# A change to a kernel

A Trainium2 kernel in Tile. Each change is traced through the code before it is run; then its result is given, and at the end why.

## The inputs

From the reference program:

~~~python
D_MODEL = 1024
BATCH = 1
SEQ = 512
DEPTH = 1
PLE_DIM = 256
CONV_WIDTH = 1024
CONV_K = 3
N_HEADS = 4
QK_DIM = 1024
V_DIM = 2048
DK = QK_DIM // N_HEADS
DV = V_DIM // N_HEADS
CHUNK = 64
EPS = 1e-6
SPLIT_SIZES = (CONV_WIDTH, CONV_WIDTH, CONV_WIDTH, CONV_WIDTH,
               QK_DIM, QK_DIM, V_DIM, V_DIM, V_DIM, N_HEADS, N_HEADS,
               D_MODEL, D_MODEL)
N_IN = sum(SPLIT_SIZES)
SPLIT_POINTS = tuple(int(s) for s in np.cumsum(SPLIT_SIZES)[:-1])
kernel_name = "hybrid_shortconv_mlstm_gated_merge"
_drawn_inputs = setup_inputs
def setup_inputs(seed: int = 0) -> dict:
    key = jax.random.key(seed)
    ks = jax.random.split(key, 16)
    nrm = jax.random.normal
    f32 = jnp.float32
    x = nrm(ks[0], (BATCH, SEQ, D_MODEL), f32)
    p = nrm(ks[1], (DEPTH, BATCH, SEQ, PLE_DIM), f32)
    g_mix = 1.0 + 0.02 * nrm(ks[2], (DEPTH, D_MODEL), f32)
    w_in = nrm(ks[3], (DEPTH, D_MODEL, N_IN), f32) * D_MODEL ** -0.5
    conv_w = nrm(ks[4], (DEPTH, CONV_K, CONV_WIDTH), f32) * CONV_K ** -0.5
    conv_b = 0.02 * nrm(ks[5], (DEPTH, CONV_WIDTH), f32)
    w_a_out = nrm(ks[6], (DEPTH, CONV_WIDTH, D_MODEL), f32) * CONV_WIDTH ** -0.5
    gb_noise = 0.1 * nrm(ks[7], (DEPTH, 2 * N_HEADS), f32)
    f_offset = jnp.concatenate([jnp.zeros((N_HEADS,), f32), jnp.linspace(3.0, 6.0, N_HEADS, dtype=f32)])
    b_gates = gb_noise + f_offset
    g_head = 1.0 + 0.02 * nrm(ks[8], (DEPTH, V_DIM), f32)
    w_b_out = nrm(ks[9], (DEPTH, V_DIM, D_MODEL), f32) * V_DIM ** -0.5
    w_o = nrm(ks[10], (DEPTH, D_MODEL, D_MODEL), f32) * D_MODEL ** -0.5
    g_ple = 1.0 + 0.02 * nrm(ks[11], (DEPTH, D_MODEL), f32)
    w_ple_gate = nrm(ks[12], (DEPTH, D_MODEL, D_MODEL), f32) * D_MODEL ** -0.5
    w_ple = nrm(ks[13], (DEPTH, PLE_DIM, D_MODEL), f32) * PLE_DIM ** -0.5
    g_final = 1.0 + 0.02 * nrm(ks[14], (D_MODEL,), f32)
    return {"x": x, "p": p, "g_mix": g_mix, "w_in": w_in, "conv_w": conv_w,
            "conv_b": conv_b, "w_a_out": w_a_out, "b_gates": b_gates,
            "g_head": g_head, "w_b_out": w_b_out, "w_o": w_o, "g_ple": g_ple,
            "w_ple_gate": w_ple_gate, "w_ple": w_ple, "g_final": g_final}
def setup_inputs(seed=0):
    import zlib
    import numpy as np
    out = dict(_drawn_inputs(seed))
    spreads = {}
    factors = {'g_mix': 4.185,
     'conv_b': 44.696,
     'g_head': 64.0,
     'g_ple': 64.0,
     'g_final': 8.251,
     'p': 8.0,
     'w_ple_gate': 8.0,
     'w_ple': 8.0}
    for name, (base, spread) in spreads.items():
        noise = np.random.default_rng([zlib.crc32(name.encode()), seed]).standard_normal(out[name].shape)
        drawn = base * np.exp(spread * noise) if base else spread * noise
        out[name] = __import__('jax').numpy.asarray(drawn.astype(out[name].dtype))
    for name, factor in factors.items():
        out[name] = (out[name] * factor).astype(out[name].dtype)
    return out
~~~

## The kernel

This version passes the check below. Parts that the changes do not touch are left out, as marked.

~~~python
from collections import deque
from contextlib import ExitStack
import concourse.bass as bass
import concourse.tile as tile
from concourse import mybir
from concourse.masks import make_identity
from concourse._compat import with_exitstack
F32 = mybir.dt.float32
F32R = mybir.dt.float32r
AF = mybir.ActivationFunctionType
ALU = mybir.AluOpType
P = 128
S = 512
NT = S // P
D = 1024
KT = D // P
PLE = 256
NH = 4
DK = 256
DV = 512
EPS = 1e-6
NEG = -1e30
XA, BA, CA, ZA = 0, 1024, 2048, 3072
Q, K, V, O, ZB = 4096, 5120, 6144, 8192, 10240
IG, GA, GB = 12288, 12296, 13320
HC = 4
HH = HC // 2
CW = 512
NRAW = 4
@with_exitstack
def hybrid_block(ctx, tc, x, p, g_mix, w_in, conv_w, conv_b, w_a_out, b_gates, g_head,
# ... lines 32 to 34 left out
    ET = mybir.EngineType
    ctx.enter_context(tc.manual_schedule(engines={ET.PE, ET.Activation, ET.DVE, ET.Pool}))
    const = ctx.enter_context(tc.tile_pool(name="const", bufs=1))
    wraw = ctx.enter_context(tc.tile_pool(name="wraw", bufs=NRAW))
    wsplit = ctx.enter_context(tc.tile_pool(name="wsplit", bufs=2))
    ps_mm = ctx.enter_context(tc.tile_pool(name="ps_mm", bufs=4, space=bass.MemoryType.PSUM))
    ps_x = ctx.enter_context(tc.tile_pool(name="ps_x", bufs=4, space=bass.MemoryType.PSUM))
    dram = ctx.enter_context(tc.tile_pool(name="dram", bufs=1, space=bass.MemoryType.DRAM))
    def open_pool(name, bufs=1, **kw):
        c = tc.tile_pool(name=name, bufs=bufs, reuse_waits="tile", **kw)
        return c, c.__enter__()
    def close(*cs):
        for c in cs:
            c.__exit__(None, None, None)
# ... lines 49 to 56 left out
    def chunk(view, k0, pieces):
        got, pos = [], 0
        for c, n in pieces:
            got.append((view[:, k0:k0 + HC, c:c + n], slice(0, HC), slice(pos, pos + n)))
            pos += n
        chunks.append(got)
        return len(chunks) - 1
    def block(view, pieces, halves=(0, HC)):
        for k0 in halves:
            operands.append((chunk(view, k0, pieces), []))
    def pair(view, p1, p2, third=None):
        b11, b21, b12, b22 = (chunk(view, k, p) for p, k in ((p1, 0), (p1, HC), (p2, 0), (p2, HC)))
        t3 = [(b12, b22, third)]
        operands.extend([(b11, [(b11, b12, None)]), (b21, [] if third else t3), (b11, [(b11, b22, None)]),
                         (b22, t3 if third else []), (b11, [(b11, b21, None)]), (b12, []), (b11, [])])
# ... lines 72 to 99 left out
    for i, (r, add) in enumerate(operands):
        last_use[r] = i
        for to, _, _ in add:
            last_use[to] = i
    state = {"raw": 0, "split": 0, "use": 0}
    raws, splits, pieces, active, fresh = {}, {}, deque(), [], []
    def load_raw(between=None):
        i = state["raw"]
        state["raw"] += 1
        raws[i] = wraw.tile([P, HC, CW], F32, name=f"wraw{i}", tag="wraw")
        for src, ks, cs in chunks[i]:
            nc.sync.dma_start(raws[i][:, ks, cs], src)
            if between:
                between = between()
    def load_free():
        while state["raw"] < len(chunks) and len(raws) < NRAW:
            load_raw()
    def split_tiles(i, h):
        parts = [wsplit.tile([P, HH, CW], F32R, name=f"w{u}{i}{h}", tag=f"w{u}{h}", align_bytes=256)
                 for u in ("hi", "lo")]
        splits.setdefault(i, []).append(parts)
        return raws[operands[i][0]][:, HH * h:HH * h + HH, :], *parts
    def split_half(i, h, e_lo=None):
        t, hi, lo = split_tiles(i, h)
        act.activation(hi, t, AF.Copy)
        (e_lo or dve).tensor_tensor(lo, t, hi.bitcast(F32), ALU.subtract)
        ks = slice(HH * h, HH * h + HH)
        for to, c, eng in operands[i][1]:
            if eng is not None:
                eng.tensor_tensor(raws[to][:, ks, :], raws[to][:, ks, :], raws[c][:, ks, :], ALU.add)
            for src, _, cs in chunks[c] if eng is None else ():
                nc.gpsimd.dma_start(raws[to][:, ks, cs], src[:, ks, :], accum_op=ALU.add)
        if h == 1:
            done(i)
    def done(i):
        for c in [c for c in raws if last_use[c] == i]:
            del raws[c]
        load_free()
    def queue_split():
        i = state["split"]
        if i < len(operands):
            state["split"] = i + 1
            pieces.extend((i, h) for h in range(2))
    def next_operand(follow=True):
        i = state["use"]
        state["use"] += 1
        while pieces:
            split_half(*pieces.popleft())
        if follow:
            queue_split()
        got = splits.pop(i)
        return [[got[kt // HH][u][:, kt % HH, :] for kt in range(HC)] for u in range(2)]
    def tick():
        new = [g for g in fresh if not next(g, True)]
        fresh.clear()
        if pieces:
            split_half(*pieces.popleft())
        active[:] = [g for g in active if not next(g, True)] + new
    def step(*some):
        tick()
        fresh.extend(g for g in some if g is not None)
    def drain():
        while active or fresh:
            tick()
    def mm3(ps, a, b, first, last, **kw):
        pe.matmul(ps, lhsT=a[0], rhs=b[0], start=first, stop=False, **kw)
        pe.matmul(ps, lhsT=a[0], rhs=b[1], start=False, stop=False, **kw)
        pe.matmul(ps, lhsT=a[1], rhs=b[0], start=False, stop=last, **kw)
    def cut(hi, lo, src, scale=None):
        if scale is None:
            act.activation(hi, src, AF.Copy)
            dve.tensor_tensor(lo, src, hi.bitcast(F32), ALU.subtract)
        else:
            act.activation(hi, src, AF.Copy, scale=scale)
            dve.scalar_tensor_tensor(lo, src, scale, hi.bitcast(F32), ALU.mult, ALU.subtract)
    def newton(e, a, r):
        dve.tensor_tensor(e, a, r, ALU.mult)
        dve.tensor_tensor(e, e, r, ALU.mult)
        dve.tensor_scalar(e, e, -0.5, 1.5, ALU.mult, ALU.add)
    ident = const.tile([P, P], F32, name="ident")
    make_identity(nc, ident)
    cmask = const.tile([P, P], F32, name="cmask")
# ... lines 182 to 184 left out
    mhalf = const.tile([P, NT], F32, name="mhalf")
    pool.memset(mhalf, -0.5)
    ones = const.tile([P, 1], F32, name="ones")
    dve.memset(ones, 1.0)
    nmr = const.tile([64, S], F32R, name="nmr", align_bytes=256)
    pool.memset(nmr.bitcast(F32), 0.0)
    sel = const.tile([64, NH, P], F32R, name="sel", align_bytes=256)
    pool.memset(sel.bitcast(F32), 0.0)
    ple_d = dram.tile([P, NT, D], F32, name="ple_d")
    yt_d = [dram.tile([P, 2, HC, H2], F32, name=f"yt_d{h}") for h in range(NH)]
    qk_d = dram.tile([P, 4, S], F32, name="qk_d")
    sg_d = [dram.tile([P, NT, CW], F32, name=f"sg_d{g}") for g in range(4)]
    z_d = {h: dram.tile([P, NT, DV], F32, name=f"z_d{h}") for h in (1, 3)}
    hn_ctx, hnp = open_pool("hn", side="right")
    hn_hi = hnp.tile([P, KT, S], F32R, name="hn_hi", align_bytes=256)
    hn_lo = hnp.tile([P, KT, S], F32R, name="hn_lo", align_bytes=256)
    hn = (hn_hi, hn_lo)
    hs_ctx, hsp = open_pool("hs", side="right")
    hs = {i: [hsp.tile([P, HC, H2], F32R, name=f"hs{i}{u}", align_bytes=256) for u in range(2)] for i in (1, 0, 3, 2)}
    tp_ctx, tp = open_pool("temps")
    def temp(tag, name=None, dt=F32):
        return tp.tile([P, S], dt, name=name or tag, tag=tag, bufs={"c": 3}.get(tag, 2))
    order = ["ma", "mb"]
    def bank(m, tag=None):
        return ps_mm.tile([P, S], F32, name="mm", tag=tag or order[m // 2], bufs=2)
    def block_fm(post=None):
        pss = [None] * 4
        for c in range(2):
            w = next_operand()
            for m in range(4):
                if c == 0:
                    pss[m] = bank(m)
                for kt in range(HC):
                    mm3(pss[m], [u[kt][:, m * P:(m + 1) * P] for u in w], [u[:, c * HC + kt, :] for u in hn],
                        c == 0 and kt == 0, c == 1 and kt == HC - 1)
                step(post(m, pss[m]) if c == 1 else None)
    def block_tm(lhs, post):
        pss = [None] * NT
        for c, (parts, k0) in enumerate(lhs):
            w = next_operand()
            for t in range(NT):
                if c == 0:
                    pss[t] = bank(t)
                for kt in range(HC):
                    mm3(pss[t], [u[:, k0 + kt, t * P:(t + 1) * P] for u in parts], [u[kt] for u in w],
                        c == 0 and kt == 0, c == len(lhs) - 1 and kt == HC - 1)
                step(post(t, pss[t]) if c == len(lhs) - 1 else None)
    def strassen(lhs, sink, fm=False, groups=1, place=None):
        acc, bb, cc, sn, sv = ([None, None] for _ in range(5))
        def product(j, banks, tag, task):
            for g in range(groups):
                w = next_operand()
                x = lhs[j * groups + g]
                for i in range(2):
                    if tag and g == 0:
                        banks[i] = bank(i, tag)
                    for f in (range(2) if fm else (0,)):
                        for kt in range(HC):
                            if fm:
                                f0 = (2 * i + f) * P
                                o, a, b = banks[i][:, f * H2:(f + 1) * H2], [u[kt][:, f0:f0 + P] for u in w], [u[:, kt, :] for u in x]
                            else:
                                o, a, b = banks[i], [u[:, kt, i * P:(i + 1) * P] for u in x], [u[kt] for u in w]
                            mm3(o, a, b, bool(tag) and g == 0 and kt == 0 and f == 0, g == groups - 1 and kt == HC - 1,
                                skip_group_check=not tag or f > 0)
                    step(task(i) if g == groups - 1 else None)
        def snap(to, i, tag, src, scale):
            to[i] = temp(tag)
            act.activation(to[i], src, AF.Copy, scale=scale)
        def out(u, v, op, n, t):
            c = place(n, t) if place else temp("c")
            dve.tensor_tensor(c, u, v, op)
            return c
        def t1(i):
            snap(sn, i, "s", acc[i], 1.0)
            yield
        def t2(i):
            c = out(sn[i], bb[i], ALU.add, 0, i)
            yield
            yield from sink(0, i, c)
        def t3(i):
            snap(sv, i, "v", cc[i], 1.0)
            yield
        def t5(i):
            snap(sn, i, "s", acc[i], -1.0)
            c = out(sn[i], cc[i], ALU.subtract, 1, i)
            yield
            yield from sink(1, i, c)
        def t6(i):
            snap(sn, i, "s", acc[i], -1.0)
            c = out(sn[i], sv[i], ALU.subtract, 1, 2 + i)
            yield
            yield from sink(1, 2 + i, c)
        a, b = order
        product(0, acc, a, t1)
        product(1, bb, b, t2)
        product(2, cc, b, t3)
        product(3, cc, None, lambda i: None)
        product(4, acc, None, t5)
        product(5, acc, None, t6)
        product(6, acc, None, lambda i: sink(0, 2 + i, acc[i]))
        order.reverse()
    def sink_conv(c, u, v, ya):
        w = [[cw[:, j * KT + c + f:j * KT + c + f + 1] for j in range(3)] for f in range(2)]
        b = [cb[:, c + f:c + f + 1] for f in range(2)]
        part = [slice(f * H2, (f + 1) * H2) for f in range(2)]
        held = {}
        def taps(f):
            to = v[:, part[f]]
            dve.tensor_scalar(to, u[:, f, 2:], w[f][2], None, ALU.mult)
            for j in range(2):
                dve.scalar_tensor_tensor(to, u[:, f, j:j + H2], w[f][j], to, ALU.mult, ALU.add)
        def put(src, h):
            to = [t[:, c:c + 2, h * H2:(h + 1) * H2] for t in ya]
            src = src.rearrange("p (f s) -> p f s", f=2)
            act.activation(to[0], src, AF.Copy)
            yield
            dve.tensor_tensor(to[1], src, to[0].bitcast(F32), ALU.subtract)
        def split(t):
            return t.rearrange("p (f s) -> p f s", f=2)
        def first(i, src):
            if i == 0:
                held["x"] = src
                return
            dve.memset(u[:, :, :2], 0.0)
            dve.tensor_tensor(u[:, :, 2:], split(held["x"]), split(src), ALU.mult)
            for f in range(2):
                yield
                taps(f)
        def second(i, src):
            if i == 0:
                for f in range(2):
                    dve.scalar_tensor_tensor(v[:, part[f]], v[:, part[f]], b[f], src[:, part[f]], ALU.add, ALU.mult)
                return
            z = temp("e", "cz")
            act.activation(z, src, AF.Sigmoid)
            dve.tensor_tensor(v, v, src, ALU.mult)
            yield
            dve.tensor_tensor(v, v, z, ALU.mult)
            yield
            yield from put(v, 0)
        def third(i, src):
            if i == 0:
                held["b"] = src
                return
            z = temp("e", "cz")
            act.activation(z, src, AF.Sigmoid)
            g = held["g"] = temp("v", "cg")
            dve.tensor_tensor(g, held["b"], src, ALU.mult)
            yield
            dve.tensor_tensor(g, g, z, ALU.mult)
        def fourth(i, src):
            if i == 0:
                held["x"] = temp("e", "cx")
                act.activation(held["x"], src, AF.Copy)
                yield
                return
            dve.tensor_copy(u[:, :, :2], u[:, :, H2:])
            dve.tensor_tensor(u[:, :, 2:], split(held["x"]), split(src), ALU.mult)
            g = held["g"]
            for f in range(2):
                yield
                taps(f)
            yield
            for f in range(2):
                dve.scalar_tensor_tensor(g[:, part[f]], v[:, part[f]], b[f], g[:, part[f]], ALU.add, ALU.mult)
            yield
            yield from put(g, 1)
        def sink(n, t, src):
            yield from ((first, fourth), (second, third))[n][t // 2](t % 2, src)
        return sink
    start_ctx, sp = open_pool("start")
    pin = sp.tile([P, NT, PLE], F32, name="pin", tag="hsf0", align_bytes=256)
    def load_p(k):
        nc.sync.dma_start(pin[:, :, k * P:(k + 1) * P],
                          p[0, 0, :, k * P:(k + 1) * P].rearrange("(t p) c -> p t c", p=P))
    load_p(0)
    load_raw(lambda: load_p(1))
    pT = [sp.tile([P, 2, S], F32R, name=f"pT{i}", tag="pT" if i else "hsf1", align_bytes=256) for i in range(2)]
    wg = sp.tile([P, KT, P], F32R, name="wg", align_bytes=256)
    prow = sp.tile([64, P], F32, name="prow")
    wg_raw = sp.tile([P, KT, 2 * NH], F32, name="wg_raw")
    bg = sp.tile([NH, 2], F32, name="bg")
    ss = sp.tile([P, NT], F32, name="ss")
    tmp = [sp.tile([P, NT], F32, name=f"rtmp{i}") for i in range(3)]
    ples = [temp(u, f"ple{i}") for i, u in enumerate("cccessvv")]
    xin = sp.tile([P, NT, D], F32, name="xin", tag="xin")
    hnf = sp.tile([P, KT, S], F32, name="hnf")
    sq = hnf[:, 0:2, :].rearrange("p k s -> p (k s)")
    for t in range(NT):
        nc.sync.dma_start(xin[:, t, :], x[0, t * P:(t + 1) * P, :])
    nc.sync.dma_start(prow[0:8, :], g_mix[0].rearrange("(c p) -> c p", p=P))
    nc.sync.dma_start(prow[8:32, :], conv_w[0].rearrange("j (c p) -> (j c) p", p=P))
    nc.sync.dma_start(prow[32:40, :], conv_b[0].rearrange("(c p) -> c p", p=P))
    nc.sync.dma_start(prow[40:56, :], g_head[0].rearrange("(c p) -> c p", p=P))
    nc.sync.dma_start(prow[56:64, :], g_ple[0].rearrange("(c p) -> c p", p=P))
    load_raw()
    nc.sync.dma_start(wg_raw, w_in_v[:, :, IG:IG + 2 * NH])
    nc.sync.dma_start(bg, b_gates[0].rearrange("(g h) -> h g", g=2))
    prm = const.tile([P, 64], F32, name="prm")
    gm = prm[:, 0:8]
# ... lines 386 to 390 left out
    def turn_p(k):
        pt = ps_x.tile([P, S], F32, name="ptp", tag="x")
        for t in range(NT):
            pe.transpose(pt[:, t * P:(t + 1) * P], pin[:, t, k * P:(k + 1) * P], ident)
        return pt
    def square_x(t):
        act.activation(sq, xin[:, t, :], AF.Square, accum_out=ss[:, t:t + 1])
    def power_x(t):
        dve.tensor_scalar(tmp[0][:, t:t + 1], ss[:, t:t + 1], 1.0 / D, EPS, ALU.mult, ALU.add)
        pool.tensor_tensor(tmp[1][:, t:t + 1], tmp[0][:, t:t + 1], mhalf[:, :1], ALU.pow)
    def scale_x(t):
        a, r, e = (u[:, t:t + 1] for u in tmp)
        dve.scalar_tensor_tensor(e, r, a, r, ALU.mult, ALU.mult)
        dve.tensor_scalar(e, e, -0.5, 1.5, ALU.mult, ALU.add)
        dve.tensor_scalar(xin[:, t, :], xin[:, t, :], r, e, ALU.mult, ALU.mult)
    def turn_x(k):
        pt = ps_x.tile([P, S], F32, name="pt", tag="x")
        for t in range(NT):
            pe.transpose(pt[:, t * P:(t + 1) * P], xin[:, t, k * P:(k + 1) * P], ident)
        cut(hn_hi[:, k, :], hn_lo[:, k, :], pt, gm[:, k:k + 1])
        pool.tensor_tensor(hnf[:, k, :], hn_hi[:, k, :].bitcast(F32), hn_lo[:, k, :].bitcast(F32), ALU.add)
    def keep_ple(t, n, ps, on_dve=False):
        u = ples[4 * n + t]
        if on_dve:
            dve.tensor_copy(u, ps)
        else:
            act.activation(u, ps, AF.Copy)
    for h in range(2):
        split_tiles(0, h)
    def split_quarter(q, e_lo):
        hi, lo = (u[:, q % HH, :] for u in splits[0][q // HH])
        raw = raws[0][:, q, :]
        act.activation(hi, raw, AF.Copy)
        e_lo.tensor_tensor(lo, raw, hi.bitcast(F32), ALU.subtract)
    for k in range(2):
        ptp = turn_p(k)
# ... lines 427 to 437 left out
    def ple_part(ps, n, k, t):
        mm3(ps, [u[:, k, t * P:(t + 1) * P] for u in pT], [whi[2 * n + k], wlo[2 * n + k]], k == 0, k == 1)
# ... lines 440 to 443 left out
    for t in range(3):
        keep_ple(t, 0, pss[t], True)
        if t < 2:
            power_x(t)
# ... lines 448 to 458 left out
    pt = ps_x.tile([P, S], F32, name="pt", tag="x")
# ... lines 460 to 488 left out
    for g in range(2):
        src = wg_raw[:, :, g * NH:(g + 1) * NH]
        dve.tensor_copy(wg[:, :, 32 * g:32 * g + NH], src)
        dve.tensor_tensor(wg[:, :, 64 + 32 * g:64 + 32 * g + NH], src,
                          wg[:, :, 32 * g:32 * g + NH].bitcast(F32), ALU.subtract)
    for r in (0, 32):
        dve.tensor_copy(sel[r:r + NH], ident[r:r + NH, r:r + NH].unsqueeze(2).broadcast_to([NH, NH, P]))
    a11, a12 = (hnf[:, c * HC:(c + 1) * HC, :H2] for c in range(2))
    a21, a22 = (hnf[:, c * HC:(c + 1) * HC, H2:] for c in range(2))
    hsf = [sp.tile([P, HC, H2], F32, name=f"hsf{i}", tag=f"hsf{i}", align_bytes=256) for i in range(2)]
    dve.tensor_tensor(hsf[0], a22, a21, ALU.subtract)
    dve.tensor_tensor(hsf[1], hsf[0], a11, ALU.add)
    dve.tensor_tensor(a12, hsf[1], a12, ALU.subtract)
    dve.tensor_tensor(a21, a11, a21, ALU.subtract)
    def left():
        for i, src, scale in ((0, hsf[0], 1.0), (3, a12, 1.0), (1, hsf[1], -1.0), (2, a21, 1.0)):
            act.activation(hs[i][0], src, AF.Copy, scale=scale)
            yield
            dve.scalar_tensor_tensor(hs[i][1], src, scale, hs[i][0].bitcast(F32), ALU.mult, ALU.subtract)
            yield
    hq = [[u[:, c * HC:(c + 1) * HC, v * H2:(v + 1) * H2] for u in hn] for c, v in ((0, 0), (1, 0), (1, 1))]
    hn_lhs = [hq[0], hq[1], hs[0], hs[3], hs[1], hs[2], hq[2]]
    def keep_qk(m, ps):
        u = temp("eevv"[m], "qk_s")
        act.activation(u, ps, AF.Copy)
        nc.gpsimd.dma_start(qk_d[:, m, :], u)
        yield
    rows = sp.tile([NH, 8, S], F32, name="rows", tag="xin")
    li, lf, la, u1, off, bcf, ul0f, mxf = (rows[:, i, :] for i in range(8))
    bc, ul0, mx, lfv = (u.rearrange("h (t l) -> h t l", l=P) for u in (bcf, ul0f, mxf, lf))
    PAIR = {(j, t): t * (t + 1) // 2 + j for t in range(NT) for j in range(t + 1)}
    ul = rows[:, 2:5, :].rearrange("h a b -> h (a b)").rearrange("h (n s) -> h n s", s=P)
    negm, mrow = li, lf
    carry = const.tile([NH, NT], F32, name="carry")
    def gate_rows():
# ... lines 524 to 532 left out
        dve.tensor_scalar(u1, la, 1.0, None, ALU.add)
        dve.scalar_tensor_tensor(off, u1, 1.0, la, ALU.subtract, ALU.subtract)
        yield
        act.activation(la, u1, AF.Ln)
        yield
        yield
        dve.scalar_tensor_tensor(lf, lf, 0.0, off, ALU.min, ALU.add)
        dve.tensor_tensor(lf, lf, la, ALU.subtract)
        yield
        for t in range(NT):
            dve.tensor_tensor_scan(bc[:, t, :], ones[:NH].broadcast_to([NH, P]), lfv[:, t, :], 0.0, ALU.mult, ALU.add)
        dve.tensor_tensor(ul0f, li, bcf, ALU.subtract)
        dve.tensor_copy(ul[:, 0, :], ul0[:, 0, :])
        yield
# ... lines 547 to 553 left out
        for t in range(NT):
            if t == 0:
                init = -3.0e38
            else:
                dve.tensor_tensor(carry[:, t:t + 1], mx[:, t - 1, P - 1:P], bc[:, t - 1, P - 1:P], ALU.add)
                init = carry[:, t:t + 1]
# ... lines 560 to 562 left out
        dve.tensor_scalar(negm, mxf, -1.0, None, ALU.mult)
        dve.tensor_tensor(mrow, negm, bcf, ALU.subtract)
        yield
        ptc = ps_x.tile([P, S], F32, name="ptc", tag="x")
# ... lines 567 to 570 left out
        dve.tensor_copy(nmr[0:NH], negm)
        dve.tensor_tensor(nmr[32:32 + NH], negm, nmr[0:NH].bitcast(F32), ALU.subtract)
        yield
        dve.tensor_copy(colsb, ptc[:, :56])
        for _ in range(4):
            yield
        act.activation(enm.rearrange("p t h -> p (t h)"), colsb[:, 40:], AF.Exp)
    colsb = const.tile([P, 56], F32, name="colsb")
    enm = const.tile([P, NT, NH], F32, name="enm")
    w = next_operand()
    for m in range(4):
        for kt in range(HC):
            mm3(pss[m], [u[kt][:, m * P:(m + 1) * P] for u in w], [u[:, HC + kt, :] for u in hn],
                False, kt == HC - 1)
        step(keep_qk(m, pss[m]))
        if m == 1:
            psg = ps_x.tile([P, S], F32, name="psg", tag="x")
            for k in range(KT):
                pe.matmul(psg, lhsT=wg[:, k, :], rhs=hn_hi[:, k, :], start=k == 0, stop=False)
                pe.matmul(psg, lhsT=wg[:, k, :], rhs=hn_lo[:, k, :], start=False, stop=k == KT - 1)
            active.append(gate_rows())
    def sink_gate(g):
        def sink(n, t, src):
            sg = temp("e", "sg") if n == 0 and t > 1 else src
            act.activation(sg, src, AF.Sigmoid)
            nc.gpsimd.dma_start(sg_d[g + n][:, t, :], sg)
            yield
        return sink
    active.append(left())
    strassen(hn_lhs, sink_gate(0))
    drain()
    close(start_ctx)
    POFF = [0, 512, 896, 1152]
    T0 = [0, 128, 256, 384]
    def ptile(u, j, t):
        a = POFF[j] + (t - j) * P
        return u[:, a:a + P]
    def turn(h, y):
        yc = hp.tile([P, 2, 2, HC, H2], F32, name="yc", tag="vv", align_bytes=256)[:, 0]
        pts = {}
        for i in range(3):
            for v in range(2 * i - 2, 2 * i) if i else ():
                act.activation(yc[:, :, v, :], pts[v].rearrange("p (h s) -> p h s", h=2), AF.Copy,
                               scale=gh[:, 4 * h + v:4 * h + v + 1])
            for v in range(2 * i, 2 * i + 2) if i < 2 else ():
                pts[v] = ps_x.tile([P, S], F32, name="pty", tag="x")
                for t in range(NT):
                    pe.transpose(pts[v][:, t * P:(t + 1) * P], y[:, t, v * P:(v + 1) * P], ident)
            if i < 2:
                yield
        nc.gpsimd.dma_start(yt_d[h], yc)
    def scores(h, qk, pr, pp, done, raw):
        if raw is not None:
# ... lines 624 to 629 left out
        pnb = ps_x.tile([P, S], F32, name="pnb", tag="x")
        pe.matmul(pnb, lhsT=sel[:, h, :], rhs=nmr, start=True, stop=True)
        yield
        negb = hq2.tile([P, S], F32, name="negb")
        act.activation(negb, pnb, AF.Copy)
        negd = hq2.tile([P, NT, P], F32, name="negd")
# ... lines 636 to 638 left out
        for k in range(NT + 3):
            if k < NT:
                t0 = min(T0[k], 256)
                sc[k] = ps_x.tile([P, S], F32, name="sc", tag="x")
                for d in range(2):
                    mm3(sc[k][:, t0:S], [u[:, 2 + d, k * P:(k + 1) * P] for u in qk],
                        [u[:, d, t0:S] for u in qk], d == 0, d == 1)
                e[k] = temp("e")
                for t in range(k, NT):
                    c = 4 * PAIR[(k, t)] + h
                    src = negd[:, t, :] if t == k else negb[:, t * P:(t + 1) * P]
                    act.activation(e[k][:, t * P:(t + 1) * P], src, AF.Exp, bias=colsb[:, c:c + 1])
            sl = {j: slice(POFF[j], POFF[j] + S - T0[j]) for j in range(k - 3, k) if 0 <= j < NT}
            if k - 2 in sl:
                act.activation(pr[0][:, sl[k - 2]], pp[:, sl[k - 2]], AF.Copy)
            if k - 3 in sl:
                dve.tensor_tensor(pr[1][:, sl[k - 3]], pp[:, sl[k - 3]], pr[0][:, sl[k - 3]].bitcast(F32), ALU.subtract)
            if k - 1 in sl:
                j = k - 1
# ... lines 658 to 663 left out
    def head(h):
        qk, vv = [], []
        def cut_qk(m, ps):
            if not qk:
                both = hp.tile([P, 2, 4, S], F32R, name="qk", tag="qk", align_bytes=256)
                qk.extend(both[:, i] for i in range(2))
            if m is None:
                return
            cut(qk[0][:, m, :], qk[1][:, m, :], ps)
            yield
        raw = None
        if h == 0:
            next(cut_qk(None, None), None)
            raw = hp.tile([P, 2, 4, S], F32, name="qk_raw", tag="vv", align_bytes=256)[:, 0]
            for m in range(4):
                nc.sync.dma_start(raw[:, m, :], qk_d[:, m, :])
        else:
            block_fm(cut_qk)
        pr = [hq2.tile([P, 1280], F32R, name=f"pr{i}", align_bytes=256) for i in range(2)]
        pp = hq2.tile([P, 1280], F32, name="pp")
        gt = []
        def sink_vo(n, t, src):
            if n == 0:
                if not vv:
                    both = hp.tile([P, 2, NT, DV], F32R, name="vv", tag="vv", align_bytes=256)
                    vv.extend(both[:, i] for i in range(2))
                act.activation(vv[0][:, t, :], src, AF.Copy)
                if t < 2:
                    yield
                dve.tensor_tensor(vv[1][:, t, :], src, vv[0][:, t, :].bitcast(F32), ALU.subtract)
            elif h % 2:
                so = temp("e", "so")
                act.activation(so, src, AF.Sigmoid)
                pool.tensor_tensor(gt[0][:, t, :], gt[0][:, t, :], so, ALU.mult)
            else:
                act.activation(gt[0][:, t, :], src, AF.Sigmoid)
            yield
        def scored():
            both = hp.tile([P, 2, NT, DV], F32, name="gty", tag="qk", align_bytes=256)
            gt.extend(both[:, i] for i in range(2))
            if h % 2:
                nc.gpsimd.dma_start(gt[0], z_d[h])
        active.append(scores(h, qk, pr, pp, scored, raw))
        strassen(hn_lhs, sink_vo)
        gt, y = gt
        den, dabs, inv, hss, hr, *htmp = (cols[:, i, :] for i in range(8))
        def denominators(psd):
            dve.tensor_copy(den, psd[:, :NT])
            dve.scalar_tensor_tensor(dabs, den, -1.0, den, ALU.mult, ALU.max)
            dve.tensor_tensor(dabs, dabs, enm[:, :, h], ALU.max)
            dve.reciprocal(inv, dabs)
            yield
        def weighted_sum(t, ps):
            dve.tensor_scalar(y[:, t, :], ps, inv[:, t:t + 1], None, ALU.mult)
            junk = temp("e", "junk")
            act.activation(junk, y[:, t, :], AF.Square, accum_out=hss[:, t:t + 1])
            yield
        late = []
        for t in range(NT):
            ps = ps_x.tile([P, S], F32, name="pv", tag="x")
            for j in range(t + 1):
                mm3(ps, [ptile(u, j, t) for u in pr], [u[:, j, :] for u in vv], j == 0, j == t)
            if t == 1:
                psd = ps_x.tile([P, S], F32, name="psd", tag="x")
                for i in range(NT):
                    pe.matmul(psd[:, i:i + 1], lhsT=pp[:, i * P:(i + 1) * P], rhs=ones, start=True, stop=True)
            late.append(weighted_sum(t, ps))
            if t == 0:
                step()
            else:
                step(*([denominators(psd)] if t == 1 else []), *late)
                late = []
        def norm(t):
            dve.scalar_tensor_tensor(y[:, t, :], y[:, t, :], hr[:, t:t + 1], gt[:, t, :], ALU.mult, ALU.mult)
        def rsqrt():
            a, r, e = htmp
            dve.tensor_scalar(a, hss, 1.0 / DV, EPS, ALU.mult, ALU.add)
            pool.tensor_tensor(r, a, mhalf, ALU.pow)
            yield
            newton(e, a, r)
            dve.tensor_tensor(hr, r, e, ALU.mult)
            for t in range(NT) if h % 2 else ():
                norm(t)
                if t == 1:
                    yield
        def sink_z(n, t, src):
            sz = temp("e", "sz")
            act.activation(sz, src, AF.Sigmoid)
            if n == 1:
                dve.tensor_tensor(src, sz, src, ALU.mult)
                nc.gpsimd.dma_start(z_d[h + 1][:, t, :], src)
                yield
                return
# ... lines 757 to 760 left out
            yield
        active.append(rsqrt())
        if h % 2 == 0:
            strassen(hn_lhs, sink_z)
        return y
    def finish(h, y, wait):
        for _ in range(wait):
            yield
        yield from turn(h, y)
    hp_ctx, hp = open_pool("heads")
    hq_ctx, hq2 = open_pool("scores")
    cols = hq2.tile([P, 8, NT], F32, name="cols")
    for h in range(NH):
        y = head(h)
        active.append(finish(h, y, 2 + h % 2))
    strassen(hn_lhs, sink_gate(2))
    drain()
    close(hq_ctx)
    ya = [hp.tile([P, KT, S], F32R, name=f"ya{i}", tag=t, align_bytes=256) for i, t in enumerate(("qk", "vv"))]
    mp_ctx, mp = open_pool("merge")
    m = mp.tile([P, NT, D], F32, name="m", tag="m")
    cv_ctx, cvp = open_pool("conv")
    cu = cvp.tile([P, 2, H2 + 2], F32, name="cu")
    cv = cvp.tile([P, S], F32, name="cv")
    for c in range(0, KT, 2):
        strassen(hn_lhs, sink_conv(c, cu, cv, ya), True)
    close(hs_ctx, hn_ctx)
    wb_ctx, wbp = open_pool("wb", side="right")
    yf = [wbp.tile([P, 2, HC, H2], F32, name=f"yf{h}") for h in range(NH)]
    for h in (0, 2, 1, 3):
        nc.gpsimd.dma_start(yf[h], yt_d[h])
    hsf = [wbp.tile([P, HC, H2], F32, name=f"yhs{g}") for g in range(2)]
    units = {}
    def left_high(k):
        j, g = divmod(k, 2)
        a11, a21, a12, a22 = (yf[2 * g + r][:, v] for r, v in ((0, 0), (0, 1), (1, 0), (1, 1)))
        src = (a11, a12, hsf[g], a12, hsf[g], a21, a22)[j]
        both = wbp.tile([P, 2, HC, H2], F32R, name=f"l{k}", tag=f"ring{k % 3}", align_bytes=256)
        units[k] = [both[:, u] for u in range(2)]
        scale = -1.0 if j == 4 else 1.0
        act.activation(units[k][0], src, AF.Copy, scale=scale)
        return lambda: dve.scalar_tensor_tensor(both[:, 1], src, scale, both[:, 0].bitcast(F32), ALU.mult, ALU.subtract)
    def left_first():
        for _ in range(5):
            yield
        for k in range(3):
            low = left_high(k)
            yield
            low()
            yield
        for g in range(2):
            (a11, a21), a22 = (yf[2 * g][:, v] for v in range(2)), yf[2 * g + 1][:, 1]
            dve.tensor_tensor(hsf[g], a22, a21, ALU.subtract)
            yield
            dve.tensor_tensor(a21, a11, a21, ALU.subtract)
            yield
    def left_heads():
        yield
        yield
        for k in range(3, 14):
            low = left_high(k)
            yield
            low()
            if k in (4, 5):
                dve.tensor_tensor(hsf[k - 4], hsf[k - 4], yf[2 * (k - 4)][:, 0], ALU.add)
            yield
            if k in (4, 5):
                a12 = yf[2 * (k - 4) + 1][:, 0]
                dve.tensor_tensor(a12, hsf[k - 4], a12, ALU.subtract)
    def gate_conv(n):
        sga = [temp(u, "sga") for u in "sscc"]
        for t in range(NT):
            nc.sync.dma_start(sga[t], sg_d[2 + n][:, t, :])
        def post(t, ps):
            dve.tensor_tensor(m[:, t, n * CW:(n + 1) * CW], sga[t], ps, ALU.mult)
            yield
        return post
    active.append(left_first())
    for n in range(2):
        block_tm([(ya, 0), (ya, HC)], gate_conv(n))
    mg = [hp.tile([P, KT, S], F32R, name=f"mg{i}", tag=t, align_bytes=256) for i, t in enumerate(("qk", "vv"))]
    sgb = deque()
    todo = deque((n, t) for n, ts in ((0, (0, 1)), (1, range(NT)), (0, (2, 3))) for t in ts)
    def load_gate():
        if todo:
            n, t = todo.popleft()
            sgb.append(temp("e", "sgb"))
            nc.sync.dma_start(sgb[-1], sg_d[n][:, t, :])
    def turn_half(dst, src, n, h):
        ss = slice(h * H2, (h + 1) * H2)
        pts = [ps_x.tile([P, S], F32, name="pth", tag="x") for _ in range(2)]
        k0 = n * HC
        for i in range(HC):
            for t in range(2):
                pe.transpose(pts[i // 2][:, (i % 2) * H2 + t * P:(i % 2) * H2 + (t + 1) * P],
                             src[:, 2 * h + t, (k0 + i) * P:(k0 + i + 1) * P], ident)
        yield
        for i in range(2):
            cut(*[u[:, k0 + 2 * i:k0 + 2 * i + 2, ss] for u in dst], pts[i].rearrange("p (f s) -> p f s", f=2))
    def sink_heads(n, t, src):
        sg = sgb.popleft()
        mc = m[:, t, n * CW:(n + 1) * CW]
        dve.tensor_tensor(sg, sg, src, ALU.mult)
        dve.tensor_tensor(mc, mc, sg, ALU.add)
        load_gate()
        yield
        if t % 2:
            yield from turn_half(mg, m, n, t // 2)
    for _ in range(2):
        load_gate()
    active.append(left_heads())
    strassen(units, sink_heads, groups=2)
    close(wb_ctx, cv_ctx)
    def turn_to(dst, src, n, scale):
        ks = range(n * HC, (n + 1) * HC)
        yield
        pts = {}
        for i in range(3):
            if i > 0:
                for k in ks[2 * i - 2:2 * i]:
                    cut(dst[0][:, k, :], dst[1][:, k, :], pts[k], scale[:, k:k + 1])
            for k in ks[2 * i:2 * i + 2]:
                pts[k] = ps_x.tile([P, S], F32, name="ptk", tag="x")
                for t in range(NT):
                    pe.transpose(pts[k][:, t * P:(t + 1) * P], src[:, t, k * P:(k + 1) * P], ident)
            yield
    ep_ctx, ep = open_pool("end")
    h2_ctx, h2p = open_pool("h2", side="right")
    h2 = [h2p.tile([P, KT, S], F32R, name=f"h2_{i}", align_bytes=256) for i in range(2)]
    xr = ep.tile([P, NT, D], F32, name="xr")
    for t in range(NT):
        nc.gpsimd.dma_start(xr[:, t, :], x[0, t * P:(t + 1) * P, :])
    gfin = ep.tile([P, D], F32, name="gfin")
    nc.gpsimd.dma_start(gfin, g_final.partition_broadcast(P))
    ple = ep.tile([P, NT, D], F32, name="ple")
    nc.gpsimd.dma_start(ple, ple_d)
    ess = ep.tile([P, NT, 2], F32, name="ess")
    etot = ep.tile([P, NT], F32, name="etot")
    er = ep.tile([P, NT], F32, name="er")
    etmp = [ep.tile([P, NT], F32, name=f"etmp{i}") for i in range(3)]
    half = [slice(0, CW), slice(CW, D)]
    def add_residual(n):
        def post(t, ps):
            sl = xr[:, t, half[n]]
            dve.tensor_tensor(sl, sl, ps, ALU.add)
            sq = temp("c", "esq")
            act.activation(sq, sl, AF.Square, accum_out=ess[:, t, n:n + 1])
            yield
        return post
    post = add_residual(0)
    pss = [None] * NT
    w = {}
    for c, ts in ((1, (0, 1)), (0, (0, 1)), (1, (2, 3)), (0, (2, 3))):
        if c not in w:
            w[c] = next_operand(len(w) == 0)
        for t in ts:
            if c == 1:
                pss[t] = bank(t)
            for kt in range(HC):
                mm3(pss[t], [u[:, c * HC + kt, t * P:(t + 1) * P] for u in mg], [u[kt] for u in w[c]],
                    c == 1 and kt == 0, c == 0 and kt == HC - 1)
            if (c, t) == (1, 3):
                queue_split()
            step(post(t, pss[t]) if c == 0 else None)
    active.append(turn_to(h2, xr, 0, gp))
    block_tm([(mg, 0), (mg, HC)], add_residual(1))
    active.append(turn_to(h2, xr, 1, gp))
    def norm_scale():
        yield
        a, r, e = etmp
        dve.tensor_tensor(etot, ess[:, :, 0], ess[:, :, 1], ALU.add)
        dve.tensor_scalar(a, etot, 1.0 / D, EPS, ALU.mult, ALU.add)
        pool.tensor_tensor(r, a, mhalf, ALU.pow)
        yield
        newton(e, a, r)
        dve.tensor_tensor(er, r, e, ALU.mult)
    active.append(norm_scale())
    fss = ep.tile([P, NT, 4], F32, name="fss")
    xg = mp.tile([P, NT, D], F32, name="xg", tag="m")[:, :, half[0]]
    def gated(ps, t, c):
        sl = xr[:, t, c]
        g = temp("e")[:, :c.stop - c.start]
        act.activation(g, ps, AF.Sigmoid, scale=er[:, t:t + 1])
        dve.tensor_tensor(g, g, ple[:, t, c], ALU.mult)
        dve.tensor_tensor(sl, sl, g, ALU.add)
    def squares(t, c, i):
        act.activation(temp("c")[:, :c.stop - c.start], xr[:, t, c], AF.Square, accum_out=fss[:, t, i:i + 1])
    def gate_embedding(t, ps):
        gated(ps, t, half[0])
        yield
        squares(t, half[0], 0)
        pool.tensor_tensor(xg[:, t, :], xr[:, t, half[0]], gfin[:, half[0]], ALU.mult)
    block_tm([(h2, 0), (h2, HC)], gate_embedding)
    base = ep.tile([P, NT], F32, name="base")
    wl = []
    def last_part(t, cs, a, b, ps):
        for c in cs:
            if c == len(wl):
                wl.append(next_operand())
            for kt in range(HC):
                mm3(ps[:, :b - a], [u[:, c * HC + kt, t * P:(t + 1) * P] for u in h2],
                    [u[kt][:, a:b] for u in wl[c]], c == 0 and kt == 0, c == 1 and kt == HC - 1)
            tick()
    fs = ep.tile([P, NT], F32, name="fs")
    def power(t, i):
        a, r, _ = (u[:, t:t + 1] for u in etmp)
        dve.tensor_scalar(a, fss[:, t, i:i + 1], 1.0 / D, base[:, t:t + 1], ALU.mult, ALU.add)
        pool.tensor_tensor(r, a, mhalf[:, :1], ALU.pow)
    def final_scale(t):
        a, r, e = (u[:, t:t + 1] for u in etmp)
        dve.scalar_tensor_tensor(e, r, a, r, ALU.mult, ALU.mult)
        dve.tensor_scalar(e, e, -0.5, 1.5, ALU.mult, ALU.add)
        dve.tensor_tensor(fs[:, t:t + 1], r, e, ALU.mult)
    def final(t, n, on_act=False):
        y = temp("sv"[n], "y")
        f = fs[:, t:t + 1]
        if n:
            dve.scalar_tensor_tensor(y, xr[:, t, half[1]], f, gfin[:, half[1]], ALU.mult, ALU.mult)
        elif on_act:
            act.activation(y, xg[:, t, :], AF.Copy, scale=f)
        else:
            dve.tensor_scalar(y, xg[:, t, :], f, None, ALU.mult)
        nc.sync.dma_start(out[0, t * P:(t + 1) * P, half[n]], y)
    pss = [bank(t) for t in range(NT)]
    for t in range(2):
        last_part(t, [0], 0, CW, pss[t])
    drain()
    for t in range(3):
        last_part(t, [1] if t < 2 else [0, 1], 0, CW, pss[t])
    psl = ps_x.tile([P, S], F32, name="mml", tag="x")
    last_part(3, [0, 1], 0, CW // 2, pss[3])
    last_part(3, [0, 1], CW // 2, CW, psl)
    dve.tensor_scalar(base, fss[:, :, 0], 1.0 / D, EPS, ALU.mult, ALU.add)
    q = [slice(CW, CW + CW // 2), slice(CW + CW // 2, D)]
    gated(pss[0], 0, half[1])
    squares(0, half[1], 1)
    power(0, 1)
    gated(pss[1], 1, half[1])
    squares(1, half[1], 1)
    power(1, 1)
    final_scale(0)
# ... lines 1002 to 1004 left out
    for n in range(2):
        final(1, n)
    gated(pss[2], 2, half[1])
    squares(2, half[1], 1)
    power(2, 1)
    gated(pss[3][:, :CW // 2], 3, q[0])
    squares(3, q[0], 1)
    final_scale(2)
    gated(psl[:, :CW // 2], 3, q[1])
    squares(3, q[1], 2)
    dve.tensor_scalar(base[:, 3:4], fss[:, 3, 1:2], 1.0 / D, base[:, 3:4], ALU.mult, ALU.add)
# ... lines 1016 to 1018 left out
    final_scale(3)
    final(3, 0, True)
    final(3, 1)
    close(ep_ctx, mp_ctx, hp_ctx, tp_ctx, h2_ctx)
_INS = ["x", "p", "g_mix", "w_in", "conv_w", "conv_b", "w_a_out", "b_gates", "g_head",
        "w_b_out", "w_o", "g_ple", "w_ple_gate", "w_ple", "g_final"]
def kernel(**inputs):
# ... lines 1026 to 1030 left out
    for name in _INS:
        a = np.ascontiguousarray(inputs[name])
        arrays[f"in_{name}"] = a
        args.append(nc.dram_tensor(f"in_{name}", a.shape, mybir.dt.from_np(a.dtype), kind="ExternalInput").ap())
    args.append(nc.dram_tensor("out_0", (1, S, D), F32, kind="ExternalOutput").ap())
# ... lines 1036 to 1040 left out
~~~

## The check

Each version is built for the chip and then run in the instruction-level simulator with its race detector on. The run must end, and the outputs must be finite and agree with the reference within bounds. A version can fail by a data race, a semaphore race, a deadlock, NaN or inf, wrong values, a read of memory that it has not written, or a refusal by the build. The simulator fills memory that was never written with NaN and refuses most reads of bytes that still belong to an earlier tile. Tile gives a tile its slot at its first write; tiles of one tag take their slots in the order in which the code first writes them, while other ready work may be reordered; a deadlock over slots is found when the kernel is built.

## Change 1, to the kernel above

~~~diff
--- before.py
+++ after.py
@@ -284,7 +284,7 @@
         product(5, acc, None, t6)
         product(6, acc, None, lambda i: sink(0, 2 + i, acc[i]))
         order.reverse()
-    def sink_conv(c, u, v, ya):
+    def sink_conv(c, u, v, ya, ct):
         w = [[cw[:, j * KT + c + f:j * KT + c + f + 1] for j in range(3)] for f in range(2)]
         b = [cb[:, c + f:c + f + 1] for f in range(2)]
         part = [slice(f * H2, (f + 1) * H2) for f in range(2)]
@@ -329,13 +329,13 @@
                 return
             z = temp("e", "cz")
             act.activation(z, src, AF.Sigmoid)
-            g = held["g"] = temp("v", "cg")
+            g = held["g"] = ct[0]
             dve.tensor_tensor(g, held["b"], src, ALU.mult)
             yield
             dve.tensor_tensor(g, g, z, ALU.mult)
         def fourth(i, src):
             if i == 0:
-                held["x"] = temp("e", "cx")
+                held["x"] = ct[1]
                 act.activation(held["x"], src, AF.Copy)
                 yield
                 return
@@ -593,7 +593,7 @@
         def sink(n, t, src):
             sg = temp("e", "sg") if n == 0 and t > 1 else src
             act.activation(sg, src, AF.Sigmoid)
-            nc.gpsimd.dma_start(sg_d[g + n][:, t, :], sg)
+            (nc.scalar if g else nc.gpsimd).dma_start(sg_d[g + n][:, t, :], sg)
             yield
         return sink
     active.append(left())
@@ -778,13 +778,15 @@
     close(hq_ctx)
     ya = [hp.tile([P, KT, S], F32R, name=f"ya{i}", tag=t, align_bytes=256) for i, t in enumerate(("qk", "vv"))]
     mp_ctx, mp = open_pool("merge")
-    m = mp.tile([P, NT, D], F32, name="m", tag="m")
     cv_ctx, cvp = open_pool("conv")
     cu = cvp.tile([P, 2, H2 + 2], F32, name="cu")
     cv = cvp.tile([P, S], F32, name="cv")
+    ct = mp.tile([P, NT, D], F32, name="ct", tag="m")
     for c in range(0, KT, 2):
-        strassen(hn_lhs, sink_conv(c, cu, cv, ya), True)
-    close(hs_ctx, hn_ctx)
+        strassen(hn_lhs, sink_conv(c, cu, cv, ya, [ct[:, i, :S] for i in range(2)]), True)
+    m = mp.tile([P, NT, D], F32, name="m", tag="m")
+    close(hs_ctx, hn_ctx, cv_ctx)
+    sg_ctx, sgp = open_pool("gates")
     wb_ctx, wbp = open_pool("wb", side="right")
     yf = [wbp.tile([P, 2, HC, H2], F32, name=f"yf{h}") for h in range(NH)]
     for h in (0, 2, 1, 3):
@@ -794,7 +796,7 @@
     def left_high(k):
         j, g = divmod(k, 2)
         a11, a21, a12, a22 = (yf[2 * g + r][:, v] for r, v in ((0, 0), (0, 1), (1, 0), (1, 1)))
-        src = (a11, a12, hsf[g], a12, hsf[g], a21, a22)[j]
+        src = (a11, a12, hsf[g], a12, a11, a21, a22)[j]
         both = wbp.tile([P, 2, HC, H2], F32R, name=f"l{k}", tag=f"ring{k % 3}", align_bytes=256)
         units[k] = [both[:, u] for u in range(2)]
         scale = -1.0 if j == 4 else 1.0
@@ -809,24 +811,33 @@
             low()
             yield
         for g in range(2):
-            (a11, a21), a22 = (yf[2 * g][:, v] for v in range(2)), yf[2 * g + 1][:, 1]
+            (a11, a21), (a12, a22) = ((yf[2 * g + r][:, v] for v in range(2)) for r in range(2))
             dve.tensor_tensor(hsf[g], a22, a21, ALU.subtract)
             yield
             dve.tensor_tensor(a21, a11, a21, ALU.subtract)
             yield
+            dve.tensor_tensor(a11, hsf[g], a11, ALU.add)
+            yield
+            if g == 0:
+                dve.tensor_tensor(a12, a11, a12, ALU.subtract)
+                yield
     def left_heads():
         yield
-        yield
         for k in range(3, 14):
+            yield
             low = left_high(k)
             yield
             low()
-            if k in (4, 5):
-                dve.tensor_tensor(hsf[k - 4], hsf[k - 4], yf[2 * (k - 4)][:, 0], ALU.add)
-            yield
-            if k in (4, 5):
-                a12 = yf[2 * (k - 4) + 1][:, 0]
-                dve.tensor_tensor(a12, hsf[k - 4], a12, ALU.subtract)
+            if k == 3:
+                yield
+                dve.tensor_tensor(yf[3][:, 0], yf[2][:, 0], yf[3][:, 0], ALU.subtract)
+    sgb = deque()
+    todo = deque((n, t) for n, ts in ((0, (0, 1)), (1, range(NT)), (0, (2, 3))) for t in ts)
+    def load_gate(to):
+        if todo:
+            n, t = todo.popleft()
+            nc.gpsimd.dma_start(to, sg_d[n][:, t, :])
+            sgb.append(to)
     def gate_conv(n):
         sga = [temp(u, "sga") for u in "sscc"]
         for t in range(NT):
@@ -836,16 +847,11 @@
             yield
         return post
     active.append(left_first())
-    for n in range(2):
-        block_tm([(ya, 0), (ya, HC)], gate_conv(n))
+    block_tm([(ya, 0), (ya, HC)], gate_conv(0))
+    for i in range(4):
+        load_gate(temp("e", "sgb") if i < 2 else sgp.tile([P, S], F32, name=f"sgx{i}"))
+    block_tm([(ya, 0), (ya, HC)], gate_conv(1))
     mg = [hp.tile([P, KT, S], F32R, name=f"mg{i}", tag=t, align_bytes=256) for i, t in enumerate(("qk", "vv"))]
-    sgb = deque()
-    todo = deque((n, t) for n, ts in ((0, (0, 1)), (1, range(NT)), (0, (2, 3))) for t in ts)
-    def load_gate():
-        if todo:
-            n, t = todo.popleft()
-            sgb.append(temp("e", "sgb"))
-            nc.sync.dma_start(sgb[-1], sg_d[n][:, t, :])
     def turn_half(dst, src, n, h):
         ss = slice(h * H2, (h + 1) * H2)
         pts = [ps_x.tile([P, S], F32, name="pth", tag="x") for _ in range(2)]
@@ -862,15 +868,14 @@
         mc = m[:, t, n * CW:(n + 1) * CW]
         dve.tensor_tensor(sg, sg, src, ALU.mult)
         dve.tensor_tensor(mc, mc, sg, ALU.add)
-        load_gate()
+        load_gate(sg)
         yield
         if t % 2:
+            yield
             yield from turn_half(mg, m, n, t // 2)
-    for _ in range(2):
-        load_gate()
     active.append(left_heads())
     strassen(units, sink_heads, groups=2)
-    close(wb_ctx, cv_ctx)
+    close(wb_ctx, sg_ctx)
     def turn_to(dst, src, n, scale):
         ks = range(n * HC, (n + 1) * HC)
         yield
@@ -888,17 +893,23 @@
     h2_ctx, h2p = open_pool("h2", side="right")
     h2 = [h2p.tile([P, KT, S], F32R, name=f"h2_{i}", align_bytes=256) for i in range(2)]
     xr = ep.tile([P, NT, D], F32, name="xr")
-    for t in range(NT):
-        nc.gpsimd.dma_start(xr[:, t, :], x[0, t * P:(t + 1) * P, :])
     gfin = ep.tile([P, D], F32, name="gfin")
-    nc.gpsimd.dma_start(gfin, g_final.partition_broadcast(P))
     ple = ep.tile([P, NT, D], F32, name="ple")
-    nc.gpsimd.dma_start(ple, ple_d)
     ess = ep.tile([P, NT, 2], F32, name="ess")
     etot = ep.tile([P, NT], F32, name="etot")
     er = ep.tile([P, NT], F32, name="er")
     etmp = [ep.tile([P, NT], F32, name=f"etmp{i}") for i in range(3)]
     half = [slice(0, CW), slice(CW, D)]
+    def load_end():
+        for n in range(2):
+            for t in range(NT):
+                nc.gpsimd.dma_start(xr[:, t, half[n]], x[0, t * P:(t + 1) * P, half[n]])
+                if t % 2:
+                    yield
+        for t in range(NT):
+            yield
+            nc.gpsimd.dma_start(ple[:, t, :], ple_d[:, t, :])
+        nc.gpsimd.dma_start(gfin, g_final.partition_broadcast(P))
     def add_residual(n):
         def post(t, ps):
             sl = xr[:, t, half[n]]
@@ -907,6 +918,9 @@
             act.activation(sq, sl, AF.Square, accum_out=ess[:, t, n:n + 1])
             yield
         return post
+    ends = load_end()
+    next(ends)
+    active.append(ends)
     post = add_residual(0)
     pss = [None] * NT
     w = {}
~~~

### Trace

1. The diff in order.
 - `sink_conv` gains `ct`. The gate product `g` moves from temp tag "v" to `ct[0]`, and `held["x"]` of `fourth` moves from temp tag "e" to `ct[1]`.
 - `sink_gate`: the store to `sg_d[2..3]` moves from `nc.gpsimd` to `nc.scalar`.
 - `ct` is a [P, NT, D] tile of pool "merge", tag "m", bufs=1. `m`, with the same tag, is now made after the conv loop.
 - `cv_ctx` is closed right after the conv loop, and pool "gates" is opened.
 - `left_high`, `left_first`, `left_heads`: j=4 reads `a11`, and the in-place updates of `yf` move.
 - `load_gate` takes a destination. Four are preloaded (two temps "e", two `sgx`), and each `sg` is then reloaded in place.
 - `sink_heads` gets one more yield.
 - The loads of `xr`, `ple` and `gfin` become the generator `load_end`.

2. New operands of `sink_conv`. `ct[:, i, :S]` is a [128, 512] F32 SBUF view, the shape and dtype of the old temps. ACT and DVE write and read it. `g` is written whole by `dve.tensor_tensor(g, held["b"], src, ALU.mult)` before it is read, and `held["x"]` is written whole by its `activation`. Legality closes here. Lifetime is taken in steps 3 to 5.

3. Suspicion: does the last read of `ct` come before the first write of `m`? Both share tag "m" with one slot, so `m` gets the slot at its first write, once `ct` is released by all its accessors. The last conv pass is c=6. Its final product is `product(6, acc, None, lambda i: sink(0, 2 + i, acc[i]))`, and i=1 gives sink(0, 3, ..), which is `fourth(1, src)`. `step` runs `tick()` first and only then extends `fresh`, so at the end of `strassen` this generator has not run at all. No `drain()` follows the loop.

4. Count the resumptions of that generator.
 - next 1: copy and product into `u`, stopping at the yield of f=0.
 - next 2: `taps(0)`.
 - next 3: `taps(1)`.
 - next 4: the two `scalar_tensor_tensor` that write `g`.
 - next 5: `put`, `act.activation(to[0], src, AF.Copy)`, which reads `g`.
 - next 6: `dve.tensor_tensor(to[1], src, to[0].bitcast(F32), ALU.subtract)`, which reads `g` = `ct[:, 0, :512]`.
 
 `yield from` adds no stop of its own, so the last read of `ct` is at next 6.

5. Count the ticks of `block_tm(..., gate_conv(0))`. `next_operand` does not tick.
 - c=0, t=0..3: ticks 1 to 4, giving nexts 1 to 4.
 - c=1, t=0: tick 5 gives next 5, then `post(0, pss[0])` enters `fresh`.
 - c=1, t=1: tick 6. Inside `tick`, `new = [g for g in fresh if not next(g, True)]` comes first. It runs post(0), hence `dve.tensor_tensor(m[:, t, n * CW:(n + 1) * CW], sga[t], ps, ALU.mult)`, which writes `m[:, 0, 0:512]`. Only afterwards does the line `active[:] = ...` run next 6, the DVE read of `ct[:, 0, :512]`.
 
 So the first write of `m` is emitted on DVE ahead of the last read of `ct`, and the two views are even the same bytes of the slot.

6. Consequence. The engine order is fixed for DVE by `tc.manual_schedule(engines={ET.PE, ET.Activation, ET.DVE, ET.Pool})`. The Trainium skill states that the VectorE queue is strict FIFO. The write of `m` needs the slot, the slot needs the release of `ct`, and the release needs the subtract that stands behind the write in the same queue. Neither can go first. In the old code `g` was in a temp of tag "v" and `m` had its own slot, so the order of tick 6 did no harm. This is a cycle over a slot.

7. The closed pool `conv`. `close(hs_ctx, hn_ctx, cv_ctx)` runs before next 1 of step 4, yet nexts 1 to 3 still touch `cu` and nexts 2 to 4 touch `cv`. The reuser, `sgx2`/`sgx3` in "gates", is first written by a DMA after all eight ticks of gate_conv(0), so in code order its write comes after those accesses. If the release of a tile covers all its accessors, the DMA waits for them. What the builder does with an access after its pool's exit is not shown by a printed line. This stays a lesser risk. `hs` and `hn` are read only by instructions already emitted, so that part of the close is clean.

8. `sink_gate` on `nc.scalar`: the issuing queue only changes who issues the copy. The source `sg` is SBUF, the copy does not cast, and Tile's semaphores order it with the sigmoid and with the later reads of `sg_d`. Closed.

9. `left_first` over ticks. nexts 6 to 11 cut k=0, 1, 2. next 12 makes hsf[0], 13 makes a21 from the old a11, 14 makes a11 = hsf + a11, 15 makes a12 = a11 − a12. nexts 16 to 18 do g=1 without its a12. Units 0 and 1 read a11, and unit 2 reads the g=0 a12, before those updates. Two `block_tm` calls give 16 ticks, so nexts 17 and 18 fall on strassen ticks 1 and 2. `left_heads` cuts k=3 (the old a12 of g=1) at its next 3 and updates `yf[3][:, 0]` at its next 5, after the new a11 of next 18. k=4 and 5 read hsf = a22 − a21, as j=2 did before. k=8 and 9 read a11, which holds what hsf held there. Values agree.

10. Ring slots: k=3 takes ring0 at strassen tick 3, after the product of unit 0 (steps 1 and 2) is emitted. k=4 takes ring1 at tick 6, after unit 1's steps 3 and 4. Closed without a cycle.

11. `load_gate(sg)`: eight items in `todo`, four preloaded, and four reloads, each after the two DVE lines that use `sg`. The reload overwrites a tile whose reader `dve.tensor_tensor(mc, mc, sg, ALU.add)` is tracked. The deque order equals the sink order, as before.

12. `load_end`: `next(ends)` loads xr half 0 for t=0, 1. Tick 1 brings t=2, 3, and ticks 2 and 3 carry on with half 1. The first residual post runs at the fourth step. `ple` and `gfin` follow within the ticks of that block, before `gate_embedding` first reads them. Closed.

13. Weighing. The slot cycle of steps 5 and 6 does not depend on timing: the order on DVE is fixed by the tick count, and the first write of `m` stands before the last read of `ct`. It ranks first. Use of `cu` and `cv` after the pool's exit is only a possible fault. The forecast is a deadlock over the single slot of tag "m", found at the build.

Verdict before the run: it deadlocks (chance of passing: 8 in 100).

### Result

The version deadlocked.

~~~text
DeadlockException: Deadlock detected!
Tile sga_6125 (needed by I-6129, InstDMACopy from kernel.py::844) is waiting for a slot of tag 's' of pool 'temps' (bufs=2); all of that tag's slots are held by sga_5967, sga_5968.
Tile sga_6128 (needed by I-6132, InstDMACopy from kernel.py::844) is waiting for a slot of tag 'c' of pool 'temps' (bufs=3); all of that tag's slots are held by sga_5969, sga_5970, sga_6127.
Tile wraw63_6083 (needed by I-6084, InstDMACopy from kernel.py::111) is waiting for a slot of tag 'wraw' of pool 'wraw' (bufs=4); all of that tag's slots are held by wraw59_5806, wraw60_5874, wraw61_5941, wraw62_6013.
Tile m_5947 (needed by I-6078, InstTensorTensor from kernel.py::846) is waiting for a slot of tag 'm' (without tag= or offset=, a tile's tag is its name) of pool 'merge' (bufs=1); all of that tag's slots are held by ct_4026.
Tile whi960_6147 (needed by I-6149, InstActivation from kernel.py::124) is waiting for a slot of tag 'whi0' of pool 'wsplit' (bufs=2); all of that tag's slots are held by whi940_5990, whi950_6061.
If the tiles on a line above must be live at the same time, raise bufs= for their tag or give some of them another tag.
  line 1050, in kernel: with tile.TileContext(nc) as tc:
~~~

## Trying a fix

Steps 5 and 6 found this: `m_5947`, needed by I-6078, waits for tag 'm' (bufs=1), held by `ct_4026`; the `sga`, `wraw63` and `whi960` lines are likely its followers. This repair emits the last `ct` read before `m` is written. Draining before the close also settles step 7; the `sgx3` access after `close(wb_ctx, sg_ctx)` is the same slip.

~~~diff
--- before.py
+++ after.py
@@ -785,4 +785,5 @@
     for c in range(0, KT, 2):
         strassen(hn_lhs, sink_conv(c, cu, cv, ya, [ct[:, i, :S] for i in range(2)]), True)
+    drain()
     m = mp.tile([P, NT, D], F32, name="m", tag="m")
     close(hs_ctx, hn_ctx, cv_ctx)
@@ -850,5 +851,5 @@
     block_tm([(ya, 0), (ya, HC)], gate_conv(0))
     for i in range(4):
-        load_gate(temp("e", "sgb") if i < 2 else sgp.tile([P, S], F32, name=f"sgx{i}"))
+        load_gate(temp("e", "sgb") if i > 1 else sgp.tile([P, S], F32, name=f"sgx{i}"))
     block_tm([(ya, 0), (ya, HC)], gate_conv(1))
     mg = [hp.tile([P, KT, S], F32R, name=f"mg{i}", tag=t, align_bytes=256) for i, t in enumerate(("qk", "vv"))]
~~~

`drain()` emits all six nexts of the last `fourth` before `m` or the pool close, so the slot wait points backwards only. `left_first` starts after it and keeps its tick count. With `sgx0` and `sgx1` serving items 0, 1, 4 and 5, their last use precedes the close; the pending last sink then uses a temp. Space is unchanged. The main risk is another fault of the moved loads or `yf` updates that the deadlock hid. Chance of passing: 80 in 100.

The patched version gave wrong values.

~~~text
output 0 (1, 512, 1024): relative error 7.477e-01 (under 2e-2 is asked for); farthest at (0, 309, 120): -26.235092163085938 for 19.049455642700195
~~~

### A second try, on top of the first

The run shows the deadlock of tag 'm' gone; a fault of the change that it hid now shows as relative error 7.477e-01. In `left_first` the new line `(a11, a21), (a12, a22) = ((yf[2 * g + r][:, v] for v in range(2)) for r in range(2))` nests two generators. Python takes both inner generators before it unpacks either, and each reads `r` only when unpacked, when `r` is 1. So `a11` and `a12` are both `yf[2 * g + 1][:, 0]`, and `a21` and `a22` both `yf[2 * g + 1][:, 1]`. Then `hsf[g]` becomes a22 - a22, zero, and the later writes spoil `yf[2 * g + 1]` while `yf[2 * g]` keeps its old halves. Step 9 took the names as meant. The repair must fix `r` when each pair is made. `left_high` unpacks one flat generator and is sound.

~~~diff
--- before.py
+++ after.py
@@ -813,5 +813,5 @@
             yield
         for g in range(2):
-            (a11, a21), (a12, a22) = ((yf[2 * g + r][:, v] for v in range(2)) for r in range(2))
+            (a11, a21), (a12, a22) = ([yf[2 * g + r][:, v] for v in range(2)] for r in range(2))
             dve.tensor_tensor(hsf[g], a22, a21, ALU.subtract)
             yield
~~~

The inner list is built while its own `r` holds, so the four names match those of `left_high`. Then `hsf[g]` is a22 - a21, `a21` is a11 - a21, `a11` is the old `hsf` sum and `a12` its difference, as in the passing kernel. The second a12 is updated at strassen tick 5, after the new a11 of tick 2. No tile, slot or tick changes. A further value fault behind this one is the remaining risk. Chance of passing: 93 in 100.

The patched version passed the check.

The pass confirms both repairs. The first run had already shown the deadlock gone, and the list brackets cured the wrong values. `drain()` cures the slot order and gives up interleaving the last `fourth` with `gate_conv(0)`; a leading yield in that post would also put the `ct` read first on DVE, but no run tried it, and it would leave the uses of `cu` and `cv` after the close. The `i > 1` hunk was tested by no run alone, so its need is not proven. The patched version was not run on a chip.

## Why change 1 failed

The rule comes from the code and the message: when the new tile must wait for the old tile's slot and the engine order is fixed, no accessor of the old tile may stand behind the new tile's first write in the same engine's queue, or depend on work that stands behind it. In the passing kernel before the change, `g` was a temp of tag "v" and `m` had its own slot.

The second fault has its rule in Python: an inner generator expression looks up the outer loop variable when it is consumed. A flat generator or an inner list sees each value of `r`; an inner generator does so only if it is consumed before the outer one moves on. The kernel before the change unpacked a flat generator there.

On a chip. The build stops while the instructions are being ordered, so no program exists and nothing reaches a chip.

The trace in hindsight. Steps 4 to 6 decided it; the counts of six nexts, and of post(0) at tick 6, recount correctly.

Step 9 is false: "Values agree." It took the four unpacked names as distinct views. The first try's run gave wrong values once the build passed, and the patched version, with inner lists, passed.

Step 7's doubt about `cu` and `cv` after the pool's exit is not settled; the patched version makes those accesses before `cv_ctx` is closed.

To carry over. When a new tile must take over the slot of an old one in a kernel with delayed generators and a manual engine order, count the ticks to the old tile's last access and to the new tile's first write. Nested generator expressions that are unpacked should also be checked for late-bound loop variables.
